# A change to a kernel

A Trainium2 kernel in Tile. Each change is traced through the code before it is run; then its result is given, and at the end why.

## The inputs

From the reference program:

~~~python
D_MODEL = 1024
BATCH = 1
SEQ = 256
DEPTH = 2
GRID_W = 64
CTX_LEN = 256
HEAD_DIM = 64
EPS = 1e-6
NEG = -1e30
N_MOD = 6
SCALE = HEAD_DIM ** -0.5
ROPE_HALF = HEAD_DIM // 2
ROPE_AXIS_FREQS = ROPE_HALF // 2
ROPE_THETA = 10000.0
SWA_Q_HEADS = 8
SWA_KV_HEADS = 2
SWA_GROUP = SWA_Q_HEADS // SWA_KV_HEADS
WINDOW = 128
BLOCK = 128
SWA_WIDTH = SWA_Q_HEADS * HEAD_DIM
SWA_KV_WIDTH = SWA_KV_HEADS * HEAD_DIM
DIFF_HEADS = 4
DIFF_V_DIM = 2 * HEAD_DIM
DIFF_QK_WIDTH = DIFF_HEADS * 2 * HEAD_DIM
DIFF_WIDTH = DIFF_HEADS * DIFF_V_DIM
ATTN_IN = SWA_WIDTH + 2 * SWA_KV_WIDTH + 2 * DIFF_QK_WIDTH + DIFF_WIDTH
POOL_WINDOWS = (2, 4, 8, 16)
POOL_GROUPS = 4
POOL_WIDTH = D_MODEL // 2
POOL_GDIM = POOL_WIDTH // POOL_GROUPS
LRU_WIDTH = D_MODEL // 2
LRU_BLOCKS = 8
LRU_BDIM = LRU_WIDTH // LRU_BLOCKS
CONV_W = 4
CONV_LEFT = CONV_W // 2
LRU_C = 8.0
REC_IN = POOL_WIDTH + 2 * LRU_WIDTH
MIX_WIDTH = SWA_WIDTH + DIFF_WIDTH
PEER_HEADS = 8
PEER_NKEYS = 128
PEER_QDIM = 256
~~~

The reference program's inputs, by name, type and shape:

~~~text
x: float32 [1, 256, 1024]
c: float32 [1, 1024]
ctx: float32 [1, 256, 1024]
c_ctx: float32 [1024]
w_mod: float32 [2, 1024, 6144]
b_mod: float32 [2, 6144]
norm_mix: float32 [2, 1024]
norm_ffn: float32 [2, 1024]
w_out: float32 [2, 1024, 1024]
attn_w_in: float32 [1, 1024, 2304]
swa_sink: float32 [1, 8]
diff_lambda: float32 [1, 4, 64]
diff_subln: float32 [1, 128]
rec_w_in: float32 [1, 1024, 1536]
pool_w: float32 [1, 4, 128, 128]
pool_scale: float32 [1, 512]
lru_conv_w: float32 [1, 4, 512]
lru_conv_b: float32 [1, 512]
lru_wa: float32 [1, 2, 8, 64, 64]
lru_ba: float32 [1, 2, 512]
lru_wx: float32 [1, 2, 8, 64, 64]
lru_bx: float32 [1, 2, 512]
lru_lambda: float32 [1, 2, 512]
peer_wq: float32 [2, 1024, 2048]
peer_subkeys: float32 [2, 8, 2, 128, 128]
peer_u: float32 [2, 16384, 1024]
peer_v: float32 [2, 16384, 1024]
final_norm: float32 [1024]
~~~

## The kernel

This version passes the check below. Parts that the changes do not touch are left out, as marked.

~~~python
import math
from contextlib import ExitStack
import concourse.bass as bass
import concourse.tile as tile
from concourse import mybir
F32 = mybir.dt.float32
F32R = mybir.dt.float32r
BF16 = mybir.dt.bfloat16
F16 = mybir.dt.float16
I32 = mybir.dt.int32
U32 = mybir.dt.uint32
AF = mybir.ActivationFunctionType
OP = mybir.AluOpType
AX = mybir.AxisListType
PSUM = bass.MemoryType.PSUM
DRAM = bass.MemoryType.DRAM
D = 1024
P = 128
C = D // P
LC = 256
LL = 256
T = LC + LL
EPS = 1e-6
HD = 64
SC = HD ** -0.5
LAM0 = 0.8 - 0.6 * math.exp(0.0)
NK = 128
# ... lines 28 to 35 left out
POOLW = (2, 4, 8, 16)
class Trunk:
    def __init__(self, tc, a):
        self.tc, self.nc, self.a = tc, tc.nc, a
        self.es = ExitStack()
    def pool(self, es, name, bufs=1, space=None):
        kw = {} if space is None else {"space": space}
        return es.enter_context(self.tc.tile_pool(name=name, bufs=bufs, **kw))
    def setup(self):
        nc, a = self.nc, self.a
        k = self.k = self.pool(self.es, "konst")
        self.w = self.pool(self.es, "weights")
        self.hp = self.pool(self.es, "acts")
        self.sm = self.pool(self.es, "small", 2)
        self.dram = self.pool(self.es, "scratch", 1, DRAM)
        self.ct = k.tile([P, C, 2], F32, name="ct")
# ... lines 52 to 58 stand in the diff
        nc.gpsimd.dma_start(self.nw, a["norms"])
        it = k.tile([P, P], F32, name="it")
        nc.gpsimd.iota(it, pattern=[[1, P]], base=0, channel_multiplier=-1,
                       allow_small_or_imprecise_dtypes=True)
        self.ident = k.tile([P, P], F32, name="ident")
        nc.vector.tensor_scalar(self.ident, it, 0.0, None, op0=OP.is_equal)
        self.iota = k.tile([P, P], F32, name="iota")
# ... lines 66 to 72 left out
    def mod_dots(self, l, n, ss=(0, 1)):
        nc = self.nc
        r = self.mp.tile([P, D], F32, tag="wm", name="wm", bufs=2)
        nc.sync.dma_start(r, self.a["wmodT"][l, n])
        for s in ss:
            j = self.mp.tile([P, D], F32, tag="modjunk", name="mj", bufs=1)
            nc.vector.scalar_tensor_tensor(j, r, 1.0, self.cb[:, s], op0=OP.mult, op1=OP.mult,
                                           accum_out=self.mv[l][:, n, s:s + 1])
    def mod_first(self, ps):
        nc = self.nc
        acc = [ps.tile([P, 2, T], F32, tag="S", name=f"macc{i}") for i in range(2)]
        for c in range(C):
            for x in range(2):
                r = self.w.tile([P, D], F32, tag="raw", name="wm0", bufs=4)
                nc.sync.dma_start(r, self.a["wmod0"][c, :, x * D:(x + 1) * D])
                for y in range(2):
                    nc.tensor.matmul(acc[x][:2, y], self.ct[:, c], r[:, y * 512:(y + 1) * 512],
# ... lines 90 to 98 stand in the diff
        for x in range(2):
            for y in range(2):
                if y:
                    nc.vector.tensor_copy(row[:, x * 2 + y], acc[x][:2, y])
                else:
                    nc.scalar.activation(row[:, x * 2 + y], acc[x][:2, y], AF.Copy)
        pt = ps.tile([P, 16, 2], F32, tag="sm", name="pmt")
        for n in range(16):
            nc.tensor.transpose(pt[:, n], row[:, n // 4, (n % 4) * P:(n % 4 + 1) * P], self.ident[:2, :2])
        nc.vector.tensor_copy(self.mv[0][:, :16], pt)
# ... lines 109 to 119 left out
    def mvec(self, l, m, c, s):
        return self.mv[l][:, m * 8 + c, s:s + 1]
    def rsqrt(self, y, x):
        V = self.nc.vector
        V.tensor_scalar(y.bitcast(I32), x.bitcast(I32), -0.5, 1597463007.0, op0=OP.mult, op1=OP.add)
        t = self.sm.tile(list(y.shape), F32, tag="rt", name="rt")
        for _ in range(3):
# ... lines 127 to 129 left out
    def norm_bcast(self, ps, np_, t0, t1):
# ... lines 131 to 137 left out
        nt = n // P
        pq = ps.tile([P, nt], F32, tag="sm", name="pq")
# ... lines 140 to 144 left out
        rs = self.sm.tile([P, nt], F32, tag="rs", name="rs")
        self.rsqrt(rs, ms)
        pb = ps.tile([P, n], F32, tag="mm", name="pb")
# ... lines 148 to 153 left out
    def h_tiles(self):
        return (self.hp.tile([P, C, T], F32R, tag="hh", name="hh"),
                self.hp.tile([P, C, T], F32R, tag="hl", name="hl"))
    def make_h(self, ps, l, half, t0, t1, out=None, o0=0, mid=None):
        nc, n = self.nc, t1 - t0
        with ExitStack() as es:
# ... lines 160 to 165 left out
            for c in range(C):
                y = np_.tile([P, n], F32, tag="hy", name="hy", bufs=3)
                nc.vector.tensor_tensor(y, self.XT[:, c, t0:t1], pb, op=OP.mult)
                for s in range(2):
                    u0, u1 = max(t0, s * LC), min(t1, (s + 1) * LC)
                    if u0 < u1:
                        nc.scalar.activation(y[:, u0 - t0:u1 - t0], y[:, u0 - t0:u1 - t0], AF.Identity,
                                             bias=self.mvec(l, half * 3, c, s),
                                             scale=self.mvec(l, half * 3 + 1, c, s))
# ... lines 175 to 178 left out
    def split(self, hi, lo, x):
        self.nc.scalar.activation(hi, x, AF.Copy)
        self.nc.vector.tensor_tensor(lo, x, hi.bitcast(F32), op=OP.subtract)
    def load_split(self, src, lo_engine=None, hi_dve=False):
        nc = self.nc
        r = self.w.tile([P, D], F32, tag="raw", name="wr", bufs=4)
        nc.sync.dma_start(r, src)
        hi = self.w.tile([P, D], F32R, tag="whi", name="whi", bufs=3)
        lo = self.w.tile([P, D], F32R, tag="wlo", name="wlo", bufs=3)
        if hi_dve:
            nc.vector.tensor_copy(hi, r)
        else:
            nc.scalar.activation(hi, r, AF.Copy)
        (lo_engine or nc.vector).tensor_tensor(lo, r, hi.bitcast(F32), op=OP.subtract)
        return hi, lo
    def mm3(self, out, w, h, t0, t1):
        nc = self.nc
        (whi, wlo), (hh, hl) = w, h
        for c in range(C):
            s = slice(c * P, (c + 1) * P)
            nc.tensor.matmul(out, whi[:, s], hh[:, c, t0:t1], start=c == 0, stop=False)
            nc.tensor.matmul(out, whi[:, s], hl[:, c, t0:t1], start=False, stop=False)
            nc.tensor.matmul(out, wlo[:, s], hh[:, c, t0:t1], start=False, stop=c == C - 1)
    def w_out(self, ps, l, mix, t0, t1):
        nc, n = self.nc, t1 - t0
        for d in range(C):
            w = self.load_split(self.a["w_out"][l, d])
            p = ps.tile([P, n], F32, tag="mm", name="po")
            self.mm3(p, w, mix, 0, n)
            for s in range(2):
                u0, u1 = max(t0, s * LC), min(t1, (s + 1) * LC)
                if u0 < u1:
                    x = self.XT[:, d, u0:u1]
                    nc.vector.scalar_tensor_tensor(x, p[:, u0 - t0:u1 - t0], self.mvec(l, 2, d, s), x,
                                                   op0=OP.mult, op1=OP.add)
    def attention(self):
        nc, a = self.nc, self.a
        with ExitStack() as es:
            ps = self.pool(es, "psA", 2, PSUM)
            self.mod_first(ps)
            h = self.make_h(ps, 0, 0, 0, T, mid=lambda: self.mod_first_fin(ps))
            ap = self.pool(es, "attn")
            cos = ap.tile([P, LL], F32, name="cos")
            sin = ap.tile([P, LL], F32, name="sin")
            msk = ap.tile([P, 2, P], BF16, name="msk")
            ib = ap.tile([P, P], BF16, name="ib")
            nc.vector.tensor_copy(ib, self.ident)
            nc.gpsimd.dma_start(cos, a["cos"])
            nc.gpsimd.dma_start(sin, a["sin"])
            nc.gpsimd.dma_start(msk, a["mask"])
            sink = ap.tile([P, 8], F32, name="sink")
            nc.gpsimd.dma_start(sink, bass.AP(tensor=a["sink"].tensor, offset=a["sink"].offset,
                                            ap=[[0, P], [1, 8]]))
            sub = ap.tile([P, P], F32, name="sub")
            nc.gpsimd.dma_start(sub, bass.AP(tensor=a["subln"].tensor, offset=a["subln"].offset,
                                           ap=[[0, P], [1, P]]))
            lv = ap.tile([P, 4, HD], F32, name="lv")
            nc.gpsimd.dma_start(lv, bass.AP(tensor=a["dlam"].tensor, offset=a["dlam"].offset,
# ... lines 237 to 244 stand in the diff
                    j = wk.tile([P, HD], F32, tag="lj", name="lj")
                    nc.vector.scalar_tensor_tensor(j, lv[:, 2 * i], 1.0, lv[:, 2 * i + 1], op0=OP.mult,
                                                           op1=OP.mult, accum_out=e2[:, i:i + 1])
                nc.scalar.activation(e2, e2, AF.Exp)
                nlam = ap.tile([P, 1], F32, name="nlam")
                nc.vector.tensor_tensor(nlam, e2[:, 1:2], e2[:, 0:1], op=OP.subtract)
                nc.vector.tensor_scalar(nlam, nlam, -LAM0, None, op0=OP.add)
# ... lines 252 to 271 stand in the diff
            self.make_h(ps, 0, 1, LC, T, self.hf, LC)
    def u_step(self, ps, l, j, h, t0, t1, raw=False):
        nc, n = self.nc, t1 - t0
        w = self.load_split(self.a["uT"][l, j], nc.gpsimd, raw)
        p = ps.tile([P, n], F32, tag="mm", name="pu")
        self.mm3(p, w, h, t0, t1)
        g = self.w.tile([P, T], F32, tag="gel", name="gel", bufs=3)[:, :n]
        nc.scalar.activation(g, p, AF.Copy if raw else AF.Gelu)
        nc.scalar.dma_start(self.Gd[l][j][:, t0:t1], g)
    def u_fill(self, ps, h):
        for j in range(XU):
            self.u_step(ps, 0, j, h, 0, LC, True)
            yield
# ... lines 285 to 406 stand in the diff
        sk = rp.tile([P, 16, NK], F32, name="skey")
        nc.sync.dma_start(sk, a["skeys"][l])
        st = [rp.tile([P, 16, NK], F32, name=f"st{i}") for i in range(nt)]
        for hp in range(16):
            w = self.load_split(a["wq"][l, hp])
            p = ps.tile([P, n], F32, tag="mm", name="pq")
            self.mm3(p, w, h, 0, n)
            qT = rp.tile([P, n], F32, tag="qT", name="qT", bufs=2)
            nc.scalar.activation(qT, p, AF.Copy)
            s = ps.tile([P, nt, NK], F32, tag="sm", name="pscore")
            for i in range(nt):
                nc.tensor.matmul(s[:, i], qT[:, i * P:(i + 1) * P], sk[:, hp], start=True, stop=True)
            for i in range(nt):
                if i % 2:
                    nc.scalar.activation(st[i][:, hp], s[:, i], AF.Copy)
# ... lines 422 to 426 left out
    def route_tile(self, l, ps, rp, s, it, Wd):
        nc = self.nc
        V = nc.vector
# ... lines 430 to 476 left out
        V.tensor_reduce(z, e, axis=AX.X, op=OP.add)
        V.reciprocal(z, z)
        V.tensor_tensor(e, e, z[:, :, None].to_broadcast([P, HEADS, TOPK]), op=OP.mult)
        V.tensor_scalar(e, e, WSC, None, op0=OP.mult)
        pt = ps.tile([P, 3, P], F32, tag="sm", name="ptr")
# ... lines 482 to 490 left out
        HB = 4
        lag = []
        def flush(x):
            stg, A, B, u0, t0 = x
            for q0 in range(u0, u0 + HB, 4):
                pw = ps.tile([P, 4, P], F32, tag="pw", name="pw")
# ... lines 497 to 503 left out
        for t0 in range(0, P, TG):
            stg = rp.tile([P, NK, TG], F32, tag="stg", name="stg", bufs=2)
            for u0 in range(t0, t0 + TG, HB):
                A = rp.tile([P, HB, P], F16, tag="A", name="A", bufs=4)
                B = rp.tile([P, 2, HB, P], F16, tag="B", name="B", bufs=4)
# ... lines 509 to 522 left out
    def peer(self, l, t0, extra=None):
# ... lines 524 to 527 left out
        with ExitStack() as es:
            ps = self.pool(es, f"psU{l}", 2, PSUM)
            h = self.make_h(ps, l, 1, t0, T) if l else self.hf
            rp = self.pool(es, f"route{l}")
            r = self.routing(l, ps, rp, None, h, n, Wd)
            next(r)
            es.enter_context(self.tc.manual_schedule(engines={mybir.EngineType.PE}))
# ... lines 535 to 537 left out
            for j in range(NK):
                self.u_step(ps, l, j, h, LC if l == 0 and j < XU else 0, n)
                pe += 0.5 if l == 0 and j < XU else 1.0
                while done * pet < total * pe * PACE:
                    c = next(r, None)
                    if c is None:
                        break
# ... lines 545 to 555 stand in the diff
                    wb = vp.tile([P, n // TG, JB, TG], F32, tag="wb", name="wb")
                    nc.sync.dma_start(wb, Wd[:, :, j:j + JB, :].rearrange("g i j t -> i g j t"))
                g = vp.tile([P, n], F32, tag="gr", name="gr", bufs=3)
                nc.sync.dma_start(g, Gd[j])
                if l == 0 and j < XU:
                    nc.scalar.activation(g[:, :LC], g[:, :LC], AF.Gelu)
                w = self.load_split(a["vT"][l, j])
                G = vp.tile([P, n], F32, tag="G", name="G")
                nc.vector.tensor_tensor(G.rearrange("p (g t) -> p g t", t=TG), wb[:, :, j % JB, :],
                                        g.rearrange("p (g t) -> p g t", t=TG), op=OP.mult)
                gh = vp.tile([P, n], F32R, tag="gh", name="gh")
                gl = vp.tile([P, n], F32R, tag="gl", name="gl")
                self.split(gh, gl, G)
                for d in range(C):
                    s = slice(d * P, (d + 1) * P)
# ... lines 571 to 578 left out
            for d in range(C):
                for s in range(2):
                    u0, u1 = max(t0, s * LC), min(T, (s + 1) * LC)
                    if u0 < u1:
                        x = self.XT[:, d, u0:u1]
                        nc.vector.scalar_tensor_tensor(x, y[d][:, u0 - t0:u1 - t0], self.mvec(l, 5, d, s), x,
                                                       op0=OP.mult, op1=OP.add)
    def mod_rest(self):
        for n in range(40, 48):
            self.mod_dots(0, n)
            yield
        self.mod_fin(0, 5)
        for n in range(48):
            self.mod_dots(1, n, (0, 1) if n < 16 else (1,))
# ... lines 593 to 723 stand in the diff
            ps = self.pool(es, "psF", 2, PSUM)
            fp = self.pool(es, "fin", 2)
            pb = self.norm_bcast(ps, fp, LC, T)
            for c in range(C):
                o = fp.tile([P, LL], F32, tag="fo", name="fo")
                nc.vector.scalar_tensor_tensor(o, pb, self.nw[:, 4, c:c + 1], self.XT[:, c, LC:],
                                               op0=OP.mult, op1=OP.mult)
                nc.sync.dma_start(self.a["out"][c * P:(c + 1) * P], o)
    def run(self):
        self.setup()
        self.Gd = [self.dram.tile([NK, P, T - l * LC], F32, name=f"Gd{l}") for l in range(2)]
# ... lines 735 to 740 stand in the diff
def _layout(i):
    import numpy as np
    f = {k: np.asarray(v) for k, v in i.items()}
    o = {}
    def blocks(w):
        k, n = w.shape[-2:]
        lead = w.shape[:-2]
        w = w.reshape(lead + (k // P, P, n // P, P))
        m = len(lead)
        return w.transpose(tuple(range(m)) + (m + 2, m + 1, m, m + 3)).reshape(lead + (n // P, P, k))
    def chunks(v):
        v = v.reshape(v.shape[:-1] + (v.shape[-1] // P, P))
        return np.moveaxis(v, -1, 0)
    seq = np.concatenate([f["ctx"][0], f["x"][0]], axis=0)
# ... lines 755 to 780 left out
    for gi, nm in enumerate(("lru_wa", "lru_wx")):
# ... lines 782 to 800 left out
    rc = [1.0 / (np.clip(t - x // 2 + x, 0, LL) - np.clip(t - x // 2, 0, LL)) for x in POOLW]
# ... lines 802 to 818 left out
~~~

## The check

Each version is built for the chip and then run in the instruction-level simulator with its race detector on. The run must end, and the outputs must be finite and agree with the reference within bounds. A version can fail by a data race, a semaphore race, a deadlock, NaN or inf, wrong values, a read of memory that it has not written, or a refusal by the build. The simulator fills memory that was never written with NaN and refuses most reads of bytes that still belong to an earlier tile. Tile gives a tile its slot at its first write; tiles of one tag take their slots in the order in which the code first writes them, while other ready work may be reordered; a deadlock over slots is found when the kernel is built.

## Change 1, to the kernel above

~~~diff
--- before.py
+++ after.py
@@ -52,7 +52,6 @@
         nc.sync.dma_start(self.ct, a["ccT"])
         self.XT = k.tile([P, C, T], F32, name="XT")
         nc.scalar.activation(self.ct, self.ct, AF.Silu)
-        self.cb = k.tile([P, 2, D], F32, name="cb")
         self.bm = k.tile([P, 2, 48], F32, name="bm")
         nc.gpsimd.dma_start(self.bm, a["bmod"])
         self.nw = k.tile([P, 5, C], F32, name="nw")
@@ -90,9 +89,14 @@
                                      start=c == 0, stop=c == C - 1)
             if c < 4:
                 nc.sync.dma_start(self.XT[:, c * 2:c * 2 + 2], self.a["xT"][:, c * 2:c * 2 + 2])
+        self.macc = acc
+    def mod_pool(self, es, l):
+        nc = self.nc
+        self.mp = self.pool(es, f"modp{l}")
+        self.cb = self.mp.tile([P, 2, D], F32, name="cb")
         nc.sync.dma_start(self.cb, bass.AP(tensor=self.a["cc"].tensor, offset=self.a["cc"].offset,
                                            ap=[[0, P], [1, 2 * D]]))
-        self.macc = acc
+        nc.scalar.activation(self.cb, self.cb, AF.Silu)
     def mod_first_fin(self, ps):
         nc, acc = self.nc, self.macc
         row = self.hp.tile([2, 4, T], F32, tag="hl", name="mrow")
@@ -237,8 +241,7 @@
                                           ap=[[0, P], [1, 4 * HD]]))
             with ExitStack() as es2:
                 wk = self.pool(es2, "projw", 2)
-                self.mp = self.pool(es2, "modp0")
-                nc.scalar.activation(self.cb, self.cb, AF.Silu)
+                self.mod_pool(es2, 0)
                 self.project(ps, ap, wk, h, cos, sin)
                 e2 = ap.tile([P, 2], F32, name="e2")
                 for i in range(2):
@@ -252,20 +255,17 @@
                 nc.vector.tensor_scalar(sub, sub, 1.0 - LAM0, None, op0=OP.mult)
             for m in range(2, 5):
                 self.mod_fin(0, m)
-            mx = ap.tile([P, 2, C, LC], F32R, name="mix")
-            mix = (mx[:, 0], mx[:, 1])
+            self.hf = self.h_tiles()
+            mix = tuple(x[:, :, LC:] for x in self.hf)
             cst = (sink, msk, ib, sub, nlam)
             wk = self.pool(es, "attw", 2)
-            for tt in range(2):
-                for _ in self.att_tile(ps, wk, tt, mix, cst):
-                    pass
+            for _ in self.att_seg(ps, wk, 0, mix, cst):
+                pass
             self.w_out(ps, 0, mix, 0, LC)
-            self.hf = self.h_tiles()
             hc = self.make_h(ps, 0, 1, 0, LC, self.hf)
             f = self.u_fill(ps, hc)
-            for tt in range(2, 4):
-                for _ in self.att_tile(ps, wk, tt, mix, cst):
-                    next(f, None)
+            for _ in self.att_seg(ps, wk, 1, mix, cst):
+                next(f, None)
             self.w_out(ps, 0, mix, LC, T)
             for _ in f:
                 pass
@@ -285,122 +285,143 @@
     def project(self, ps, ap, wk, h, cos, sin):
         nc, a = self.nc, self.a
         qk = []
-        vt = ap.tile([P, 4, 5, P], F32, name="vt")
+        vt = ap.tile([P, 4, 4, P], F32, name="vt")
+        vh = ap.tile([P, 4, P], F32R, name="vh")
+        vl = ap.tile([P, 4, P], F32R, name="vl")
         rest = [(0, n) for n in range(16, 40)]
         for nt in range(18):
             w = self.load_split(a["w_in"][nt], nc.gpsimd)
             p = ps.tile([P, T], F32, tag="mm", name="pp")
             self.mm3(p, w, h, 0, T)
             if nt < 13:
-                o = ap.tile([P, T], F32, name=f"qk{nt}")
-                qk.append(o)
-                nc.scalar.activation(o[:, :LC], p[:, :LC], AF.Copy)
+                hi = ap.tile([P, T], F32R, name=f"qh{nt}")
+                lo = ap.tile([P, T], F32R, name=f"ql{nt}")
+                qk.append((hi, lo))
+                self.split(hi[:, :LC], lo[:, :LC], p[:, :LC])
                 sw = wk.tile([P, LL], F32, tag="sw", name="sw")
                 for b in range(4):
                     nc.scalar.activation(sw[b * 32:(b + 1) * 32],
                                          p[(b ^ 1) * 32:(b ^ 1) * 32 + 32, LC:], AF.Copy)
                 nc.vector.tensor_tensor(sw, sw, sin, op=OP.mult)
-                nc.vector.tensor_tensor(o[:, LC:], p[:, LC:], cos, op=OP.mult)
-                nc.vector.tensor_tensor(o[:, LC:], o[:, LC:], sw, op=OP.add)
+                o = wk.tile([P, LL], F32, tag="ro", name="ro")
+                nc.vector.tensor_tensor(o, p[:, LC:], cos, op=OP.mult)
+                nc.vector.tensor_tensor(o, o, sw, op=OP.add)
+                nc.vector.tensor_copy(hi[:, LC:], o)
+                nc.gpsimd.tensor_tensor(lo[:, LC:], o, hi[:, LC:].bitcast(F32), op=OP.subtract)
             else:
                 o = wk.tile([P, T], F32, tag="vT", name="vT")
                 nc.scalar.activation(o, p, AF.Copy)
                 pt = ps.tile([P, 4, P], F32, tag="sm", name="ptv")
                 for b in range(4):
                     nc.tensor.transpose(pt[:, b], o[:, b * P:(b + 1) * P], self.ident)
-                nc.vector.tensor_copy(vt[:, :, nt - 13], pt)
+                if nt == 13:
+                    self.split(vh, vl, pt)
+                else:
+                    nc.vector.tensor_copy(vt[:, :, nt - 14], pt)
             for _ in range(2):
                 if rest:
                     self.mod_dots(*rest.pop(0))
-        self.vt, self.qk = vt, qk
-    def att_tile(self, ps, wk, tt, mix, cst):
+        self.vt, self.vs, self.qk = vt, (vh, vl), qk
+    def scores(self, ps, tt, pr, nk, cst):
+        nc, qk, swa = self.nc, self.qk, pr < 4
+        t = slice(tt * P, (tt + 1) * P)
+        (qh, ql), (kh, kl) = (qk[pr], qk[4]) if swa else (qk[pr + 1], qk[pr + 5])
+        mask = swa and tt >= 2
+        S = ps.tile([P, 2, T], F32, tag="S", name="S")[:, :, :nk]
+        for n, (x, y) in enumerate(((qh, kh), (qh, kl), (ql, kh))):
+            for i in range(2):
+                r = slice(i * HD, i * HD + HD)
+                nc.tensor.matmul(S[:, i], x[r, t], y[r, :nk], start=n == 0, stop=n == 2 and not mask)
+        if mask:
+            mb = 3 if tt == 2 else 2
+            for i in range(2):
+                nc.tensor.matmul(S[:, i, mb * P:(mb + 1) * P], cst[2], cst[1][:, tt - 2], start=False, stop=True)
+        return S
+    def softmax(self, wk, S, pr, nk, cst):
+        nc, swa = self.nc, pr < 4
+        mx = wk.tile([P, 2], F32, tag="mx", name="mx", bufs=4)
+        nc.vector.tensor_reduce(mx, S, axis=AX.X, op=OP.max)
+        if swa:
+            sk = cst[0][:, pr:pr + 5:4]
+            nc.vector.scalar_tensor_tensor(mx, mx, SC, sk, op0=OP.mult, op1=OP.max)
+            nc.vector.tensor_scalar(mx, mx, -1.0, None, op0=OP.mult)
+        else:
+            nc.vector.tensor_scalar(mx, mx, -SC, None, op0=OP.mult)
+        E = wk.tile([P, 2, T], F32, tag="E", name="E")[:, :, :nk]
+        sume = wk.tile([P, 2], F32, tag="sume", name="sume", bufs=4)
+        for i in range(2):
+            nc.scalar.activation(E[:, i], S[:, i], AF.Exp, bias=mx[:, i:i + 1], scale=SC,
+                                 accum_out=sume[:, i:i + 1])
+        if swa:
+            se = wk.tile([P, 2], F32, tag="se", name="se", bufs=4)
+            nc.vector.tensor_tensor(se, sk, mx, op=OP.add)
+            nc.scalar.activation(se, se, AF.Exp)
+            nc.vector.tensor_tensor(sume, sume, se, op=OP.add)
+        nc.vector.reciprocal(sume, sume)
+        if not swa:
+            nc.vector.tensor_tensor(sume[:, 1:2], sume[:, 1:2], cst[4], op=OP.mult)
+        nc.vector.tensor_scalar(E[:, 0], E[:, 0], sume[:, 0:1], None, op0=OP.mult)
+        if swa:
+            nc.vector.tensor_scalar(E[:, 1], E[:, 1], sume[:, 1:2], None, op0=OP.mult)
+        else:
+            nc.vector.scalar_tensor_tensor(E[:, 0], E[:, 1], sume[:, 1:2], E[:, 0], op0=OP.mult, op1=OP.add)
+        return E
+    def att_seg(self, ps, wk, seg, mix, cst):
         nc = self.nc
         mh, ml = mix
-        qk, vt = self.qk, self.vt
-        sink, msk, ib, sub, nlam = cst
-        kT, dq, dk = qk[4], qk[5:9], qk[9:13]
-        t = slice(tt * P, (tt + 1) * P)
-        to = slice((tt % 2) * P, (tt % 2) * P + P)
-        nk = LC if tt < 2 else T
+        nk = LC * (seg + 1)
         nb = nk // P
-        dn = wk.tile([P, 4, P], F32, tag="dn", name="dn")
-        ssq = wk.tile([P, 4], F32, tag="ssq", name="ssq")
-        for pr in range(8):
-            S = ps.tile([P, 2, T], F32, tag="S", name="S")[:, :, :nk]
-            swa = pr < 4
+        vh, vl = self.vs
+        def transp(E, i):
+            pt = ps.tile([P, 4, P], F32, tag="sm", name="pt")[:, :nb]
+            for b in range(nb):
+                nc.tensor.transpose(pt[:, b], E[:, i, b * P:(b + 1) * P], self.ident)
+            return pt
+        for pr in range(4):
+            hi = [wk.tile([P, 4, LC], F32R, tag="PTh", name=f"PTh{i}")[:, :nb] for i in range(2)]
+            lo = [wk.tile([P, 4, LC], F32R, tag="PTl", name=f"PTl{i}")[:, :nb] for i in range(2)]
+            for x in range(2):
+                E = self.softmax(wk, self.scores(ps, seg * 2 + x, pr, nk, cst), pr, nk, cst)
+                for i in range(2):
+                    to = slice(x * P, (x + 1) * P)
+                    self.split(hi[i][:, :, to], lo[i][:, :, to], transp(E, i))
+                yield
+            po = ps.tile([P, LC], F32, tag="mm", name="poT")
             for i in range(2):
-                q, kk = (qk[pr], kT) if swa else (dq[pr - 4], dk[pr - 4])
-                r = slice(i * HD, i * HD + HD)
-                mask = swa and tt >= 2
-                nc.tensor.matmul(S[:, i], q[r, t], kk[r, :nk], start=True, stop=not mask)
-                if mask:
-                    mb = 3 if tt == 2 else 2
-                    nc.tensor.matmul(S[:, i, mb * P:(mb + 1) * P], ib, msk[:, tt - 2],
-                                     start=False, stop=True)
-            mx = wk.tile([P, 2], F32, tag="mx", name="mx", bufs=4)
-            nc.vector.tensor_reduce(mx, S, axis=AX.X, op=OP.max)
-            if swa:
-                sk = sink[:, pr:pr + 5:4]
-                nc.vector.scalar_tensor_tensor(mx, mx, SC, sk, op0=OP.mult, op1=OP.max)
-                nc.vector.tensor_scalar(mx, mx, -1.0, None, op0=OP.mult)
-            else:
-                nc.vector.tensor_scalar(mx, mx, -SC, None, op0=OP.mult)
-            E = wk.tile([P, 2, T], F32, tag="E", name="E")[:, :, :nk]
-            sume = wk.tile([P, 2], F32, tag="sume", name="sume", bufs=4)
-            for i in range(2):
-                nc.scalar.activation(E[:, i], S[:, i], AF.Exp, bias=mx[:, i:i + 1], scale=SC,
-                                     accum_out=sume[:, i:i + 1])
-            if swa:
-                se = wk.tile([P, 2], F32, tag="se", name="se", bufs=4)
-                nc.vector.tensor_tensor(se, sk, mx, op=OP.add)
-                nc.scalar.activation(se, se, AF.Exp)
-                nc.vector.tensor_tensor(sume, sume, se, op=OP.add)
-            nc.vector.reciprocal(sume, sume)
-            if swa:
-                for i in range(2):
-                    nc.vector.tensor_scalar(E[:, i], E[:, i], sume[:, i:i + 1], None, op0=OP.mult)
-                po = ps.tile([P, P], F32, tag="mm", name="poT")
-                for i in range(2):
-                    pt = ps.tile([P, 4, P], F32, tag="sm", name="pt")[:, :nb]
-                    for b in range(nb):
-                        nc.tensor.transpose(pt[:, b], E[:, i, b * P:(b + 1) * P], self.ident)
-                    PT = wk.tile([P, 4, P], F32, tag="PT", name="PT", bufs=3)[:, :nb]
-                    if i:
-                        nc.scalar.activation(PT, pt, AF.Copy)
-                    else:
-                        nc.vector.tensor_copy(PT, pt)
-                    for b in range(nb):
-                        nc.tensor.matmul(po[i * HD:(i + 1) * HD], vt[:, b, 0, i * HD:(i + 1) * HD],
-                                         PT[:, b], start=b == 0, stop=b == nb - 1)
-                self.split(mh[:, pr, to], ml[:, pr, to], po)
-            else:
-                nc.vector.tensor_tensor(sume[:, 1:2], sume[:, 1:2], nlam, op=OP.mult)
-                nc.vector.tensor_scalar(E[:, 0], E[:, 0], sume[:, 0:1], None, op0=OP.mult)
-                nc.vector.scalar_tensor_tensor(E[:, 0], E[:, 1], sume[:, 1:2], E[:, 0],
-                                               op0=OP.mult, op1=OP.add)
-                pt = ps.tile([P, 4, P], F32, tag="sm", name="pt")[:, :nb]
+                r = slice(i * HD, (i + 1) * HD)
                 for b in range(nb):
-                    nc.tensor.transpose(pt[:, b], E[:, 0, b * P:(b + 1) * P], self.ident)
-                PT = wk.tile([P, 4, P], F32, tag="PT", name="PT", bufs=3)[:, :nb]
+                    nc.tensor.matmul(po[r], vh[:, b, r], hi[i][:, b], start=b == 0, stop=False)
+                    nc.tensor.matmul(po[r], vh[:, b, r], lo[i][:, b], start=False, stop=False)
+                    nc.tensor.matmul(po[r], vl[:, b, r], hi[i][:, b], start=False, stop=b == nb - 1)
+            self.split(mh[:, pr], ml[:, pr], po)
+        dn = [wk.tile([P, 4, P], F32, tag="dn", name=f"dn{x}") for x in range(2)]
+        ssq = wk.tile([P, 2, 4], F32, tag="ssq", name="ssq")
+        for pr in range(4):
+            for x in range(2):
+                E = self.softmax(wk, self.scores(ps, seg * 2 + x, pr + 4, nk, cst), pr + 4, nk, cst)
+                pt = transp(E, 0)
+                PT = wk.tile([P, 4, P], F32, tag="PT", name="PT")[:, :nb]
                 nc.scalar.activation(PT, pt, AF.Copy)
                 pd = ps.tile([P, P], F32, tag="mm", name="pd")
                 for b in range(nb):
-                    nc.tensor.matmul(pd, PT[:, b], vt[:, b, pr - 3], start=b == 0, stop=b == nb - 1)
-                nc.scalar.activation(dn[:, pr - 4], pd, AF.Copy)
+                    nc.tensor.matmul(pd, PT[:, b], self.vt[:, b, pr], start=b == 0, stop=b == nb - 1)
+                nc.scalar.activation(dn[x][:, pr], pd, AF.Copy)
                 sj = wk.tile([P, P], F32, tag="sj", name="sj")
-                nc.vector.scalar_tensor_tensor(sj, dn[:, pr - 4], 1.0, dn[:, pr - 4], op0=OP.mult,
-                                               op1=OP.mult, accum_out=ssq[:, pr - 4:pr - 3])
-            yield
+                nc.vector.scalar_tensor_tensor(sj, dn[x][:, pr], 1.0, dn[x][:, pr], op0=OP.mult,
+                                               op1=OP.mult, accum_out=ssq[:, x, pr:pr + 1])
+                yield
         V = nc.vector
         V.tensor_scalar(ssq, ssq, 1.0 / P, EPS, op0=OP.mult, op1=OP.add)
-        rs = wk.tile([P, 4], F32, tag="drs", name="drs")
+        rs = wk.tile([P, 2, 4], F32, tag="drs", name="drs")
         self.rsqrt(rs, ssq)
-        for i in range(4):
-            V.scalar_tensor_tensor(dn[:, i], dn[:, i], rs[:, i:i + 1], sub, op0=OP.mult, op1=OP.mult)
-        pt = ps.tile([P, 4, P], F32, tag="sm", name="ptd")
-        for i in range(4):
-            nc.tensor.transpose(pt[:, i], dn[:, i], self.ident)
-        self.split(mh[:, 4:8, to], ml[:, 4:8, to], pt)
+        for x in range(2):
+            for i in range(4):
+                V.scalar_tensor_tensor(dn[x][:, i], dn[x][:, i], rs[:, x, i:i + 1], cst[3], op0=OP.mult, op1=OP.mult)
+            pt = ps.tile([P, 4, P], F32, tag="sm", name="ptd")
+            for i in range(4):
+                nc.tensor.transpose(pt[:, i], dn[x][:, i], self.ident)
+            to = slice(x * P, (x + 1) * P)
+            self.split(mh[:, 4:8, to], ml[:, 4:8, to], pt)
     def routing(self, l, ps, rp, qpool, h, n, Wd):
         nc, a = self.nc, self.a
         nt = n // P
@@ -545,11 +566,13 @@
                     done += c
             for _ in r:
                 pass
+        if l == 0:
+            self.rec_consts()
         with ExitStack() as es:
             ps = self.pool(es, f"psV{l}", 1, PSUM)
             vp = self.pool(es, f"vph{l}", 2)
             if extra:
-                self.mp = self.pool(es, "modp1")
+                self.mod_pool(es, 1)
             y = [ps.tile([P, n], F32, name=f"y{d}") for d in range(C)]
             for j in range(NK):
                 if j % JB == 0:
@@ -593,131 +616,234 @@
             yield
         for m in range(6):
             self.mod_fin(1, m, (0, 1) if m < 2 else (1,))
+    def rec_consts(self):
+        nc, a, V = self.nc, self.a, self.nc.vector
+        self.res = ExitStack()
+        rp = self.pool(self.res, "recc")
+        self.rk = k = {}
+        for nm, shape, src in (("cw", [P, 4, 5], "conv"), ("gb", [P, 2, 2, 4], "lrub"), ("lam", [P, 8], "lrul"),
+                               ("pw", [P, 4, P], "poolw"), ("psc", [P, 4], "pools"), ("rc", [P, 4, LL], "rcnt")):
+            k[nm] = rp.tile(shape, F32, name=nm)
+            nc.sync.dma_start(k[nm], a[src])
+        gh = k["gh"] = rp.tile([P, 2, 2, 4, P], F32R, name="gwh")
+        gl = k["gl"] = rp.tile([P, 2, 2, 4, P], F32R, name="gwl")
+        for d in range(2):
+            for g in range(2):
+                gw = self.w.tile([P, 4, P], F32, tag="gel", name="gw", bufs=3)
+                nc.sync.dma_start(gw, a["lruw"][:, d, g])
+                self.split(gh[:, d, g], gl[:, d, g], gw)
+        lam = k["lam"]
+        z = rp.tile([P, 8], F32, name="lz")
+        nc.scalar.activation(z, lam, AF.Abs)
+        nc.scalar.activation(z, z, AF.Exp, scale=-1.0)
+        q = rp.tile([P, 8], F32, name="lq")
+        V.tensor_scalar(q, z, 2.0, None, op0=OP.add)
+        V.reciprocal(q, q)
+        V.tensor_tensor(z, z, q, op=OP.mult)
+        V.tensor_tensor(q, z, z, op=OP.mult)
+        s = rp.tile([P, 8], F32, name="ls")
+        V.memset(s, 1.0 / 17.0)
+        for d in (15, 13, 11, 9, 7, 5, 3, 1):
+            V.tensor_tensor(s, s, q, op=OP.mult)
+            V.tensor_scalar(s, s, 1.0 / d, None, op0=OP.add)
+        V.tensor_tensor(s, s, z, op=OP.mult)
+        V.tensor_scalar(lam, lam, -1.0, 0.0, op0=OP.mult, op1=OP.max)
+        V.scalar_tensor_tensor(s, s, 2.0, lam, op0=OP.mult, op1=OP.add)
+        for nm, m in (("sp", 8.0), ("nsp", -8.0)):
+            k[nm] = rp.tile([P, 8], F32, name=nm)
+            V.tensor_scalar(k[nm], s, m, None, op0=OP.mult)
     def recurrent(self):
         nc, a = self.nc, self.a
-        V, G = nc.vector, nc.gpsimd
         with ExitStack() as es:
             ps = self.pool(es, "psR", 2, PSUM)
+            H = D // 2
+            self.src = ([a["rw_in"][n] for n in (4, 5, 6, 7, 0, 1, 2, 3, 8, 9, 10, 11)]
+                        + [a["w_out"][1, d, :, x * H:(x + 1) * H] for x in range(2) for d in range(C)])
+            self.raws, self.ws = {}, {}
+            for n in range(4):
+                self.raw_load(n)
+            for n in range(3):
+                self.raw_split(n, nc.scalar, nc.gpsimd)
             h = self.make_h(ps, 1, 0, 0, T)
             rp = self.pool(es, "rec")
             wk = self.pool(es, "recw", 2)
-            cw = rp.tile([P, 4, 5], F32, name="cw")
-            nc.sync.dma_start(cw, a["conv"])
-            gw = rp.tile([P, 2, 2, 4, P], F32, name="gw")
-            nc.sync.dma_start(gw, a["lruw"])
-            gb = rp.tile([P, 2, 2, 4], F32, name="gb")
-            nc.sync.dma_start(gb, a["lrub"])
-            lam = rp.tile([P, 8], F32, name="lam")
-            nc.sync.dma_start(lam, a["lrul"])
-            pw = rp.tile([P, 4, P], F32, name="pw")
-            nc.sync.dma_start(pw, a["poolw"])
-            psc = rp.tile([P, 4], F32, name="psc")
-            nc.sync.dma_start(psc, a["pools"])
-            rc = rp.tile([P, 4, LL], F32, name="rc")
-            nc.sync.dma_start(rc, a["rcnt"])
-            z = rp.tile([P, 8], F32, name="lz")
-            nc.scalar.activation(z, lam, AF.Abs)
-            nc.scalar.activation(z, z, AF.Exp, scale=-1.0)
-            q = rp.tile([P, 8], F32, name="lq")
-            V.tensor_scalar(q, z, 2.0, None, op0=OP.add)
-            V.reciprocal(q, q)
-            V.tensor_tensor(z, z, q, op=OP.mult)
-            V.tensor_tensor(q, z, z, op=OP.mult)
-            s = rp.tile([P, 8], F32, name="ls")
-            V.memset(s, 1.0 / 17.0)
-            for d in (15, 13, 11, 9, 7, 5, 3, 1):
-                V.tensor_tensor(s, s, q, op=OP.mult)
-                V.tensor_scalar(s, s, 1.0 / d, None, op0=OP.add)
-            V.tensor_tensor(s, s, z, op=OP.mult)
-            V.tensor_scalar(lam, lam, -1.0, 0.0, op0=OP.mult, op1=OP.max)
-            V.scalar_tensor_tensor(s, s, 2.0, lam, op0=OP.mult, op1=OP.add)
-            sp = rp.tile([P, 8], F32, name="sp8")
-            nsp = rp.tile([P, 8], F32, name="nsp8")
-            V.tensor_scalar(sp, s, 8.0, None, op0=OP.mult)
-            V.tensor_scalar(nsp, s, -8.0, None, op0=OP.mult)
-            xr = rp.tile([P, 4, 2, LC + 3], F32, name="xr")
-            V.memset(xr, 0.0)
-            xp = rp.tile([P, 4, LL + 16], F32, name="xp")
-            G.memset(xp, 0.0)
-            u = rp.tile([P, 4, T], F32, name="u")
-            for i, nt in enumerate((4, 5, 6, 7)):
-                w = self.load_split(a["rw_in"][nt])
-                p = ps.tile([P, T], F32, tag="mm", name="pr")
-                self.mm3(p, w, h, 0, T)
-                nc.scalar.activation(xr[:, i, :, 2:2 + LC], p.rearrange("p (s t) -> p s t", s=2), AF.Copy)
-                uv = u[:, i].rearrange("p (s t) -> p s t", s=2)
-                V.tensor_scalar(uv, xr[:, i, :, 0:LC], cw[:, i, 0:1], cw[:, i, 4:5], op0=OP.mult, op1=OP.add)
-                for k in range(1, 4):
-                    for sg in range(2):
-                        V.scalar_tensor_tensor(uv[:, sg], xr[:, i, sg, k:k + LC], cw[:, i, k:k + 1], uv[:, sg],
-                                               op0=OP.mult, op1=OP.add)
-            R = rp.tile([P, 2, 4, T], F32, tag="R", name="R")
-            I = rp.tile([P, 2, 4, T], F32, name="I")
-            for i in range(4):
+            with self.tc.manual_schedule():
+                self.rec_body(ps, rp, wk, h)
+    def raw_load(self, n):
+        src = self.src[n]
+        r = self.raws[n] = self.w.tile([P, D], F32, tag="raw", name="wr", bufs=4)[:, :src.shape[-1]]
+        self.nc.sync.dma_start(r, src)
+    def raw_split(self, n, he, le):
+        nc, r = self.nc, self.raws.pop(n)
+        m = r.shape[-1]
+        hi = self.w.tile([P, D], F32R, tag="whi", name="whi", bufs=3)[:, :m]
+        lo = self.w.tile([P, D], F32R, tag="wlo", name="wlo", bufs=3)[:, :m]
+        if he is nc.scalar:
+            he.activation(hi, r, AF.Copy)
+        else:
+            he.tensor_copy(hi, r)
+        le.tensor_tensor(lo, r, hi.bitcast(F32), op=OP.subtract)
+        self.ws[n] = (hi, lo)
+    def rec_body(self, ps, rp, wk, h):
+        nc, a, k = self.nc, self.a, self.rk
+        V, G, A = nc.vector, nc.gpsimd, nc.scalar
+        R = rp.tile([P, 2, 4, T], F32, name="R")
+        I = rp.tile([P, 2, 4, T], F32, name="I")
+        TH = rp.tile([P, 2, 4, T], F32, tag="TH", name="TH")
+        pm = rp.tile([P, 2, 4, LL], F32R, name="pmix")
+        gg = rp.tile([P, 4, LL], F32, name="gg")
+        acc = [ps.tile([P, 2, LL], F32, name=f"acc{i}", bufs=1) for i in range(4)]
+        us, uhl, dds = {}, {}, {}
+        engines = {3: (A, G), 4: (A, V), 5: (A, V), 6: (A, V), 7: (A, V), 8: (V, G), 9: (V, G), 10: (V, G), 11: (V, G)}
+        def nxt(n):
+            if n + 1 < len(self.src):
+                self.raw_load(n + 1)
+            if n < len(self.src):
+                self.raw_split(n, *engines.get(n, (V, G)))
+        def conv(i):
+            p = ps.tile([P, T], F32, tag="mm", name="pr")
+            self.mm3(p, self.ws.pop(i), h, 0, T)
+            u = us[i] = wk.tile([P, T], F32, tag="u", name="u")
+            uv, pv, cw = u.rearrange("p (s t) -> p s t", s=2), p.rearrange("p (s t) -> p s t", s=2), k["cw"]
+            V.tensor_scalar(uv, pv, cw[:, i, 2:3], cw[:, i, 4:5], op0=OP.mult, op1=OP.add)
+            for x, o, n in ((0, slice(2, LC), slice(0, LC - 2)), (1, slice(1, LC), slice(0, LC - 1)),
+                            (3, slice(0, LC - 1), slice(1, LC))):
+                V.scalar_tensor_tensor(uv[:, :, o], pv[:, :, n], cw[:, i, x:x + 1], uv[:, :, o],
+                                       op0=OP.mult, op1=OP.add)
+            uh = wk.tile([P, T], F32R, tag="uh", name="uh")
+            ul = wk.tile([P, T], F32R, tag="ul", name="ul")
+            V.tensor_copy(uh, u)
+            G.tensor_tensor(ul, u, uh.bitcast(F32), op=OP.subtract)
+            uhl[i] = (uh, ul)
+        def gates(i):
+            u = us.pop(i)
+            uh, ul = uhl.pop(i)
+            for gi, o in ((0, R), (1, I)):
                 for d in range(2):
-                    for gi, o in ((0, R), (1, I)):
-                        p = ps.tile([P, T], F32, tag="S", name="pg")
-                        nc.tensor.matmul(p, gw[:, d, gi, i], u[:, i], start=True, stop=True)
-                        nc.scalar.activation(o[:, d, i], p, AF.Sigmoid, bias=gb[:, d, gi, i:i + 1])
-                    G.tensor_tensor(I[:, d, i], I[:, d, i], u[:, i], op=OP.mult)
-            A = rp.tile([P, 2, 4, T], F32, name="Aa")
+                    p = ps.tile([P, T], F32, tag="sm", name="pg")
+                    nc.tensor.matmul(p, k["gh"][:, d, gi, i], uh, start=True, stop=False)
+                    nc.tensor.matmul(p, k["gh"][:, d, gi, i], ul, start=False, stop=False)
+                    nc.tensor.matmul(p, k["gl"][:, d, gi, i], uh, start=False, stop=True)
+                    A.activation(o[:, d, i], p, AF.Sigmoid, bias=k["gb"][:, d, gi, i:i + 1])
+                    if gi:
+                        G.tensor_tensor(I[:, d, i], I[:, d, i], u, op=OP.mult)
             for d in range(2):
+                x = d * 4 + i
+                A.activation(TH[:, d, i], R[:, d, i], AF.Tanh, scale=k["sp"][:, x:x + 1])
+        def pool(i):
+            p = ps.tile([P, LL], F32, tag="mm", name="pr2")
+            self.mm3(p, self.ws.pop(4 + i), h, LC, T)
+            xp = wk.tile([P, LL + 16], F32, tag="xp", name="xp")
+            G.memset(xp[:, :8], 0.0)
+            G.memset(xp[:, LL + 8:], 0.0)
+            V.tensor_copy(xp[:, 8:8 + LL], p)
+            W = POOLW[i]
+            src, ln = xp, LL + 16
+            x = 1
+            while x < W:
+                o = wk.tile([P, LL + 16], F32, tag="pl", name="pl", bufs=2)
+                ln -= x
+                G.tensor_tensor(o[:, :ln], src[:, :ln], src[:, x:x + ln], op=OP.add)
+                src, x = o, 2 * x
+            dd = dds[i] = wk.tile([P, LL], F32, tag="dd", name="dd")
+            G.tensor_tensor(dd, src[:, 8 - W // 2:8 - W // 2 + LL], k["rc"][:, i], op=OP.mult)
+            G.tensor_tensor(dd, dd, xp[:, 8:8 + LL], op=OP.subtract)
+        def pool_out(i):
+            p2 = ps.tile([P, LL], F32, tag="sm", name="pp2")
+            nc.tensor.matmul(p2, k["pw"][:, i], dds.pop(i), start=True, stop=True)
+            yo = wk.tile([P, LL], F32, tag="yo", name="yo", bufs=1)
+            V.tensor_scalar(yo, p2, k["psc"][:, i:i + 1], None, op0=OP.mult)
+            V.tensor_copy(pm[:, 0, i], yo)
+            V.tensor_tensor(pm[:, 1, i], yo, pm[:, 0, i].bitcast(F32), op=OP.subtract)
+        def gate_branch(i):
+            p = ps.tile([P, LL], F32, tag="mm", name="pr3")
+            self.mm3(p, self.ws.pop(8 + i), h, LC, T)
+            V.tensor_copy(gg[:, i], p)
+        def decay(i):
+            for d in range(2):
+                x = d * 4 + i
+                a_ = R[:, d, i]
+                A.activation(a_, a_, AF.Exp, scale=k["nsp"][:, x:x + 1])
+                a2 = self.w.tile([P, T], F32, tag="gel", name="a2", bufs=3)
+                V.tensor_tensor(a2, a_, a_, op=OP.mult)
+                V.scalar_tensor_tensor(TH[:, d, i], a2, 1.0, TH[:, d, i], op0=OP.add, op1=OP.mult)
+        def scan(i):
+            for d in range(2):
+                A.activation(TH[:, d, i], TH[:, d, i], AF.Sqrt)
+                V.tensor_tensor(I[:, d, i], I[:, d, i], TH[:, d, i], op=OP.mult)
+            V.tensor_tensor_scan(I[:, 0, i], R[:, 0, i], I[:, 0, i], 0.0, op0=OP.mult, op1=OP.add)
+            b, a_ = I[:, 1, i], R[:, 1, i]
+            V.tensor_tensor_scan(b[:, LC - 1::-1], a_[:, LC - 1::-1], b[:, LC - 1::-1], 0.0, op0=OP.mult, op1=OP.add)
+            V.tensor_tensor_scan(b[:, :LC - 1:-1], a_[:, :LC - 1:-1], b[:, :LC - 1:-1], b[:, 0:1],
+                                 op0=OP.mult, op1=OP.add)
+            V.tensor_tensor(I[:, 0, i, LC:], I[:, 0, i, LC:], I[:, 1, i, LC:], op=OP.add)
+        conv(0)
+        conv(1)
+        nxt(3)
+        conv(2)
+        nxt(4)
+        gates(0)
+        conv(3)
+        nxt(5)
+        gates(1)
+        pool(0)
+        nxt(6)
+        gates(2)
+        pool(1)
+        nxt(7)
+        gates(3)
+        decay(0)
+        pool(2)
+        nxt(8)
+        decay(1)
+        pool(3)
+        nxt(9)
+        decay(2)
+        gate_branch(0)
+        pool_out(0)
+        nxt(10)
+        decay(3)
+        gate_branch(1)
+        pool_out(1)
+        nxt(11)
+        scan(0)
+        gate_branch(2)
+        pool_out(2)
+        nxt(12)
+        scan(1)
+        gate_branch(3)
+        pool_out(3)
+        nxt(13)
+        scan(2)
+        pmx = (pm[:, 0], pm[:, 1])
+        for d in range(C):
+            self.w_half(acc, 0, d, pmx)
+            nxt(14 + d)
+            if d == 0:
+                scan(3)
+            if d == 2:
+                rm = rp.tile([P, 2, 4, LL], F32R, tag="TH", name="rmix")
+                A.activation(gg, gg, AF.Gelu)
                 for i in range(4):
-                    k = d * 4 + i
-                    nc.scalar.activation(A[:, d, i], R[:, d, i], AF.Exp, scale=nsp[:, k:k + 1])
-            for d in range(2):
-                for i in range(4):
-                    k = d * 4 + i
-                    nc.scalar.activation(R[:, d, i], R[:, d, i], AF.Tanh, scale=sp[:, k:k + 1])
-                    a2 = self.w.tile([P, T], F32, tag="gel", name="a2", bufs=3)
-                    V.tensor_tensor(a2, A[:, d, i], A[:, d, i], op=OP.mult)
-                    V.scalar_tensor_tensor(R[:, d, i], a2, 1.0, R[:, d, i], op0=OP.add, op1=OP.mult)
-            for d in range(2):
-                for i in range(4):
-                    nc.scalar.activation(R[:, d, i], R[:, d, i], AF.Sqrt)
-                    V.tensor_tensor(I[:, d, i], I[:, d, i], R[:, d, i], op=OP.mult)
-            H = I
-            mhl = rp.tile([P, 2, C, LL], F32R, tag="R", name="rmh")
-            mh, ml = mhl[:, 0], mhl[:, 1]
-            for i in range(4):
-                V.tensor_tensor_scan(H[:, 0, i], A[:, 0, i], I[:, 0, i], 0.0, op0=OP.mult, op1=OP.add)
-                b = I[:, 1, i]
-                V.tensor_tensor_scan(H[:, 1, i, LC - 1::-1], A[:, 1, i, LC - 1::-1], b[:, LC - 1::-1],
-                                     0.0, op0=OP.mult, op1=OP.add)
-                V.tensor_tensor_scan(H[:, 1, i, :LC - 1:-1], A[:, 1, i, :LC - 1:-1], b[:, :LC - 1:-1],
-                                     H[:, 1, i, 0:1], op0=OP.mult, op1=OP.add)
-            for i, nt in enumerate((0, 1, 2, 3)):
-                w = self.load_split(a["rw_in"][nt], G, True)
-                p = ps.tile([P, LL], F32, tag="mm", name="pr2")
-                self.mm3(p, w, h, LC, T)
-                nc.scalar.activation(xp[:, i, 8:8 + LL], p, AF.Copy)
-                W = POOLW[i]
-                src, ln = xp[:, i], LL + 16
-                k = 1
-                while k < W:
-                    o = wk.tile([P, LL + 16], F32, tag="pl", name="pl", bufs=3)
-                    ln -= k
-                    G.tensor_tensor(o[:, :ln], src[:, :ln], src[:, k:k + ln], op=OP.add)
-                    src, k = o, 2 * k
-                dd = wk.tile([P, LL], F32, tag="dd", name="dd")
-                G.tensor_tensor(dd, src[:, 8 - W // 2:8 - W // 2 + LL], rc[:, i], op=OP.mult)
-                G.tensor_tensor(dd, dd, xp[:, i, 8:8 + LL], op=OP.subtract)
-                p2 = ps.tile([P, LL], F32, tag="sm", name="pp2")
-                nc.tensor.matmul(p2, pw[:, i], dd, start=True, stop=True)
-                yo = wk.tile([P, LL], F32, tag="yo", name="yo")
-                nc.scalar.activation(yo, p2, AF.Copy, scale=psc[:, i:i + 1])
-                self.split(mh[:, i], ml[:, i], yo)
-            for i, nt in enumerate((8, 9, 10, 11)):
-                w = self.load_split(a["rw_in"][nt], G, True)
-                p = ps.tile([P, LL], F32, tag="mm", name="pr3")
-                self.mm3(p, w, h, LC, T)
-                gg = wk.tile([P, LL], F32, tag="yo", name="gg")
-                nc.scalar.activation(gg, p, AF.Gelu)
-                hs = wk.tile([P, LL], F32, tag="hs", name="hs")
-                V.tensor_tensor(hs, H[:, 0, i, LC:], H[:, 1, i, LC:], op=OP.add)
-                V.tensor_tensor(hs, hs, gg, op=OP.mult)
-                self.split(mh[:, 4 + i], ml[:, 4 + i], hs)
-            self.w_out(ps, 1, (mh, ml), LC, T)
+                    V.tensor_tensor(gg[:, i], I[:, 0, i, LC:], gg[:, i], op=OP.mult)
+                    self.split(rm[:, 0, i], rm[:, 1, i], gg[:, i])
+        for d in range(C):
+            self.w_half(acc, 1, d, (rm[:, 0], rm[:, 1]))
+            nxt(22 + d)
+            x = self.XT[:, d, LC:]
+            V.scalar_tensor_tensor(x, acc[d // 2][:, d % 2], self.mvec(1, 2, d, 1), x, op0=OP.mult, op1=OP.add)
+    def w_half(self, acc, half, d, mix):
+        nc = self.nc
+        mh, ml = mix
+        hi, lo = self.ws.pop(12 + half * C + d)
+        o = acc[d // 2][:, d % 2]
+        for c in range(4):
+            s = slice(c * P, (c + 1) * P)
+            first = half == 0 and c == 0 and d % 2 == 0
+            last = half == 1 and c == 3
+            nc.tensor.matmul(o, hi[:, s], mh[:, c], start=first, stop=False, skip_group_check=True)
+            nc.tensor.matmul(o, hi[:, s], ml[:, c], start=False, stop=False, skip_group_check=True)
+            nc.tensor.matmul(o, lo[:, s], mh[:, c], start=False, stop=last, skip_group_check=True)
     def final(self):
         nc = self.nc
         with ExitStack() as es:
@@ -735,6 +861,7 @@
         self.attention()
         self.peer(0, 0, self.mod_rest())
         self.recurrent()
+        self.res.close()
         self.peer(1, LC)
         self.final()
         self.es.close()
~~~

### Trace

1. Hunks in order.
 - setup drops `cb`. `mod_first` keeps `self.macc`, and the new `mod_pool` puts `cb` [P,2,1024] in `modp{l}`.
 - attention: `mix` becomes the upper half of `self.hf` (tags `hh`, `hl`), and `att_seg` replaces `att_tile`.
 - project: q/k become hi/lo F32R pairs, and v gives `vh`, `vl`, `vt`.
 - `scores`, `softmax`, `att_seg`: tags S, sm, mm, E, PTh, PTl, PT, dn, ssq.
 - peer: `rec_consts` opens pool `recc` before `vph0`, and `mod_pool(es, 1)` is used.
 - recurrent: `manual_schedule()` around `rec_body`, tags raw/whi/wlo, u/uh/ul, xp, pl, dd, TH, and four `acc` banks.
 - run: `self.res.close()`.

2. `cb`: who writes it before `mod_dots` reads it? `mod_pool` issues the DMA and then the in-place Silu, both before `project` and before the `extra` generator is used. Each pool instance gets its own load, so neither Silu is applied twice. That closes it.

3. `mix` in `hf`: could h still be in use? `project` reads the old h. The first write of new `hf` is the `self.split(mh[:, pr], ...)` in segment 0, after every `mm3` of project. `w_out(ps, 0, mix, 0, LC)` reads columns 256..511 of `hf`. `make_h(..., 0, LC, self.hf)` then writes columns 0..255, and segment 1 rewrites the upper half after w_out's reads. Tile tracks these overlaps. Closed.

4. `scores`: `S[:, i]` is 512 fp32, one bank each. For i=0 and i=1 the starts fall in different banks, so interleaving with n outer clears nothing of the other group. The bf16 mask matmul adds on columns whose bits are set. In `psA` the banks are S 2x2, sm 2, mm 2, which makes 8. Fits.

5. `att_seg` slots: `PTh` has 2 buffers and holds hi[0], hi[1]. Both are first written in x=0 and last read by the `po` matmuls. The next pr's hi[0] waits only for matmuls that come earlier in the code. `dn` has two tiles on two slots. No cycle here.

6. `po[r]` with r=64..127 is now an F32R matmul to output partitions 64..127, where the removed code used F32 operands. Is that legal? The Trainium skill says the output's start partition gives the column tile, and that float32r matmuls force the full column group. It does not say that a start at 64 is refused. This stays open as a possible refusal.

7. Space in recurrent, bytes per partition. Printed konst is about 19300, weights 16384+12288+12288+6144 = 47104, acts 32768, `recc` about 22900. `rec` is 3x16384+8192+4096 = 61440. `recw` is 3x4096+2176+2176+2048+1024 = 19712. The total is about 203200 against about 212,800. The left-out konst tiles are unseen, but about 9.6 KB remain.

8. Weight ring in `rec_body`: `whi` has 3 slots. Splits 0, 1, 2 are made ahead. `nxt(3)` follows `conv(0)`, which consumes weight 0. `nxt(8)` needs weight 5's slot, consumed by `pool(1)`. `nxt(14+d)` needs weight 11+d, already consumed. `len(self.src)` is 12+16 = 28, so the last load is 27 and d=5 of the second half splits it. The weight ring holds.

9. `acc`: d=0, c=0 starts and clears the bank. d=1 has `first` false, finds its bits clear and overwrites. Half 1 adds, since the bits are then set. Correct.

10. The u ring: `u = us[i] = wk.tile([P, T], F32, tag="u", name="u")` names no `bufs`, and `wk = self.pool(es, "recw", 2)`, so there are two slots. The calls run `conv(0)`, `conv(1)`, `nxt(3)`, `conv(2)`, `nxt(4)`, `gates(0)`. u0 takes slot 0 and u1 slot 1. In `conv(2)` the `V.tensor_scalar(uv, ...)` is the first write of u2 and needs a free slot. Which access of u0 is last? It is in `gates(0)`: `G.tensor_tensor(I[:, d, i], I[:, d, i], u, op=OP.mult)` with d=0, 1. Those lines come after `conv(2)` in the code.

11. Can engines running apart still resolve it? Take the queues in code order, which `with self.tc.manual_schedule():` around the whole body asks for, with no engine set named, unlike peer's PE-only use.
 - VectorE waits at u2's first write for GpSimd's multiplies by u0.
 - GpSimd's queue holds ul0, ul1, lo3, then `G.tensor_tensor(ul, u, uh.bitcast(F32), ...)` for i=2, and only then the multiplies of `gates(0)`.
 - GpSimd's ul2 reads u2 and uh2, which VectorE writes after the blocked instruction.

 VectorE therefore waits for a GpSimd instruction standing behind another that waits for VectorE. PE is no obstacle: its `gates(0)` matmuls need only uh0 and ul0.

12. Could GpSimd pass ul2? The Trainium skill gives GpSimd's queue as strict FIFO, so not at run time. Moving the multiplies ahead would need the scheduler to reorder, which manual ordering withdraws. `uh` and `ul` have two slots as well. uh2 waits for PE's `gates(0)` reads of uh0, and ul2 for those of ul0, which adds waits without releasing u0. The cycle stands on every manual-order schedule, and none of its accesses is in a left-out line.

13. Remaining places. `conv` taps 0, 1, 3 use shifts -2, -1, +1 around tap 2, the same as the padded form. `xp` edges are zeroed at [:8] and [LL+8:]. `rm` reuses tag TH, first written at d=2 after `scan(3)` at d=0, so that one drains. `res.close()` comes after the pools of recurrent, so closing stays nested.

14. Weighing: the third `conv` before the first `gates` on a two-slot `u` ring closes a VectorE/GpSimd cycle under fixed order, and the build should find it as a slot deadlock. The F32R output at partition 64 is a possible earlier refusal, but no printed line or stated rule settles it. A race or wrong value would show only later. The forecast is a deadlock, unless manual scheduling leaves GpSimd free to reorder.

Verdict before the run: it deadlocks (chance of passing: 17 in 100).

### Result

The version deadlocked.

~~~text
DeadlockException: Deadlock detected!
Tile u_17964 (needed by I-17965, InstTensorScalarPtr from kernel.py::708) is waiting for a slot of tag 'u' (without tag= or offset=, a tile's tag is its name) of pool 'recw' (bufs=2); all of that tag's slots are held by u_17890, u_17924.
Tile wr_18167 (needed by I-18168, InstDMACopy from kernel.py::675) is waiting for a slot of tag 'raw' of pool 'weights' (bufs=4); all of that tag's slots are held by wr_17933, wr_17973, wr_18037, wr_18101.
Tile pr2_18067 (needed by I-18068, InstMatmult from kernel.py::203) is waiting for a slot of tag 'mm' of pool 'psR' (bufs=2); all of that tag's slots are held by pr_17939, pr_18003.
If the tiles on a line above must be live at the same time, raise bufs= for their tag or give some of them another tag.
  line 942, in kernel: _build(nc, {n: (v.shape, mybir.dt.from_np(v.dtype)) for n, v in lay.items()})
  line 934, in _build: with tile.TileContext(nc) as tc:
~~~

## Trying a fix

Steps 10 to 12 found it: `u_17964` is `conv(2)`'s; `u_17890` and `u_17924` await `gates(0)` and `gates(1)`. The `raw` and `mm` lines follow from it. Calling each gates before its slot's next conv cures it. The `dd` ring repeats the slip: `pool(2)` precedes `pool_out(0)`.

~~~diff
--- before.py
+++ after.py
@@ -781,10 +781,10 @@
         conv(1)
         nxt(3)
+        gates(0)
         conv(2)
         nxt(4)
-        gates(0)
+        gates(1)
         conv(3)
         nxt(5)
-        gates(1)
         pool(0)
         nxt(6)
@@ -794,16 +794,16 @@
         gates(3)
         decay(0)
+        pool_out(0)
         pool(2)
         nxt(8)
         decay(1)
+        pool_out(1)
         pool(3)
         nxt(9)
         decay(2)
         gate_branch(0)
-        pool_out(0)
         nxt(10)
         decay(3)
         gate_branch(1)
-        pool_out(1)
         nxt(11)
         scan(0)
~~~

Each reuse of a `u`, `uh`, `ul` or `dd` slot now follows the last read of its old tile in code order, and the weight splits still follow the products that free their slots. No ring grows, so the space total stays. What the deadlock may have hidden is the F32R output at partition 64, or a value fault in `acc`. These weigh less than the closed cycles. Chance of passing: 77 in 100.

The patched version was refused by the build.

~~~text
DOES NOT COMPILE: (Matmult: I-1358)Source Kernel "kernel:"File "kernel.py",line 393 [INTERNAL_ERROR] [NCC_IXCG864] ISA check failed
 6# 0x0000561915B4159B in bin/walrus_driver
[cut]
~~~

### A second try, on top of the first

The first try removed the slot deadlock, and a fault that it hid now shows. The cut message refuses a Matmult at line 393 by an ISA check. By the hunk's numbering that is `nc.tensor.matmul(po[r], vh[:, b, r], hi[i][:, b], ...)` in `att_seg`, the place step 6 left open. The change made its operands F32R and kept outputs of 64 partitions, the second at 64. The Trainium skill says that float32r forces the full column group, which likely clashes with such an output. The two products below share the form. A repair needs outputs of 128 partitions from partition 0, still in F32R. All 128 columns of `vh` and `vl` give that, one half of `po` per head, and the split takes rows `r`. Other printed F32R matmuls write 128 partitions.

~~~diff
--- before.py
+++ after.py
@@ -387,12 +387,12 @@
                     self.split(hi[i][:, :, to], lo[i][:, :, to], transp(E, i))
                 yield
-            po = ps.tile([P, LC], F32, tag="mm", name="poT")
+            po = ps.tile([P, 2, LC], F32, tag="mm", name="poT")
             for i in range(2):
                 r = slice(i * HD, (i + 1) * HD)
                 for b in range(nb):
-                    nc.tensor.matmul(po[r], vh[:, b, r], hi[i][:, b], start=b == 0, stop=False)
-                    nc.tensor.matmul(po[r], vh[:, b, r], lo[i][:, b], start=False, stop=False)
-                    nc.tensor.matmul(po[r], vl[:, b, r], hi[i][:, b], start=False, stop=b == nb - 1)
-            self.split(mh[:, pr], ml[:, pr], po)
+                    nc.tensor.matmul(po[:, i], vh[:, b], hi[i][:, b], start=b == 0, stop=False)
+                    nc.tensor.matmul(po[:, i], vh[:, b], lo[i][:, b], start=False, stop=False)
+                    nc.tensor.matmul(po[:, i], vl[:, b], hi[i][:, b], start=False, stop=b == nb - 1)
+                self.split(mh[r, pr], ml[r, pr], po[r, i])
         dn = [wk.tile([P, 4, P], F32, tag="dn", name=f"dn{x}") for x in range(2)]
         ssq = wk.tile([P, 2, 4], F32, tag="ssq", name="ssq")
~~~

Each output now spans 128 partitions from 0, the shape `mm3` already uses. `po` is 2 x 256 fp32, 2048 bytes, one bank, so PSUM still fits. The second group's start clears bits, not the first group's finished sums. Each output row depends only on its own column of v, so rows `r` keep their values. The F32R score matmuls with 64 input partitions could still be refused, and values in the new recurrent part are untested. Chance of passing: 80 in 100.

The patched version passed the check.

The patched version passed, though it was not run on a chip. It cures the deadlock and the refusal and keeps manual order, the hi/lo operands and F32R. It gives up `conv(2)` and `conv(3)` ahead of `gates(0)` and `gates(1)`, and `pool(2)` and `pool(3)` ahead of `pool_out(0)` and `pool_out(1)`. No run tested the `dd` moves alone, or shows whether the 64-partition width or the start at 64 was refused. So the second try says too much with "A repair needs outputs of 128 partitions from partition 0": such outputs were enough. That no other fault follows is shown for the check.

## Why change 1 failed

Under manual order, in a ring of two slots whose other slot item i + 1 still holds, the last reader of item i must stand, on its own engine's queue, ahead of whatever needs item i + 2. That comes from the code and the slot message. Before the change, `u` was one tile for all four blocks in pool `rec`, and no manual order held the engines.

The second fault: an F32R matmul whose output was 64 partitions, from 0 or from 64, was refused, and the form with 128 partitions from partition 0 passed. This comes from the ISA refusal and from the pass once `po` was widened. That the full column group forced by float32r is the reason is likely. The removed code had F32 operands at `po[i * HD:(i + 1) * HD]`, which passed.

On a chip. The build stops while the instructions are being ordered, so no program exists and nothing reaches a chip.

The trace in hindsight. Steps 10 to 12 decided the first fault: two `u` slots, a third first write, and a GpSimd queue with `ul2` ahead of the multiplies. They hold.

Step 6's doubt was the second fault, which the deadlock had hidden. Step 14 calls it a possible earlier refusal, but it came later: the slots are settled before the instruction check.

Step 13 goes through the remaining places of the recurrent part without the `dd` ring, where `pool(2)` stood before `pool_out(0)` on two slots.

Step 7 is false in a number: "Printed konst is about 19300". The printed tiles sum to 64 + 16384 + 384 + 160 + 3 x 512 = 18528; the rest is a guess at left-out tiles. The verdict did not rest on it.

Step 8's weight-ring recount holds.

To carry over. When a change puts a software-pipelined body under manual order, take each ring with N slots whose tiles are released in the order of their first writes, and check that the last reader of item i stands, on its own engine's queue, ahead of anything that needs item i + N. When it also turns matmul operands to F32R, check each output's partition start and width.
